# A change to a kernel

A Trainium2 kernel in raw Bass. Each change is traced through the code before it is run; then its result is given, and at the end why.

## The inputs

From the reference program:

~~~python
D_MODEL = 1024
BATCH = 1
SEQ = 2048
DEPTH = 1
DEC_BATCH = 8
DEC_SEQ = 4
PAST_LEN = 16384
PAGE_SIZE = 128
S5_WIDTH = D_MODEL // 2
S5_GROUP = 16
S5_GROUPS = S5_WIDTH // S5_GROUP
S5_STATE = 64
GLA_HEADS = 4
GLA_KEY_WIDTH = D_MODEL // 4
GLA_VAL_WIDTH = D_MODEL // 2
GLA_DK = GLA_KEY_WIDTH // GLA_HEADS
GLA_DV = GLA_VAL_WIDTH // GLA_HEADS
GLA_GATE_RANK = 16
GLA_TAU = 16.0
GLA_CHUNK = 64
D_FF = 4 * D_MODEL
EPS = 1e-6
OFF_U = 0
OFF_Q = OFF_U + S5_WIDTH
OFF_K = OFF_Q + GLA_KEY_WIDTH
OFF_V = OFF_K + GLA_KEY_WIDTH
OFF_R = OFF_V + GLA_VAL_WIDTH
OFF_A = OFF_R + GLA_VAL_WIDTH
OFF_GS = OFF_A + GLA_GATE_RANK
OFF_GG = OFF_GS + D_MODEL
IN_WIDTH = OFF_GG + D_MODEL
kernel_name = "s5_gla_gated_hybrid_step"
_drawn_inputs = setup_inputs
def setup_inputs(seed: int = 0) -> dict:
    key = jax.random.key(seed)
    ks = jax.random.split(key, 32)
    f32 = jnp.float32
    nrm = lambda i, shape, scale: jax.random.normal(ks[i], shape, f32) * scale
    n_idx = jnp.arange(S5_STATE, dtype=f32)[None, :]
    return {
        "x_prompt": nrm(0, (BATCH, SEQ, D_MODEL), 1.0),
        "x_sample": nrm(1, (DEC_BATCH, DEC_SEQ, D_MODEL), 1.0),
        "state_s5_re": nrm(2, (DEC_BATCH, S5_GROUPS, S5_STATE), 1.0),
        "state_s5_im": nrm(3, (DEC_BATCH, S5_GROUPS, S5_STATE), 1.0),
        "state_gla": nrm(4, (DEC_BATCH, GLA_HEADS, GLA_DK, GLA_DV), 0.5),
        "g_mix": 1.0 + nrm(5, (D_MODEL,), 0.02),
        "w_in": nrm(6, (D_MODEL, IN_WIDTH), D_MODEL ** -0.5),
        "lam_re": -0.5 + nrm(7, (S5_GROUPS, S5_STATE), 0.01),
        "lam_im": jnp.pi * n_idx + nrm(8, (S5_GROUPS, S5_STATE), 0.01),
        "log_dt": jax.random.uniform(ks[9], (S5_GROUPS,), f32, math.log(1e-3), math.log(1e-1)),
        "b_re": nrm(10, (S5_GROUPS, S5_STATE, S5_GROUP), (2.0 * S5_GROUP) ** -0.5),
        "b_im": nrm(11, (S5_GROUPS, S5_STATE, S5_GROUP), (2.0 * S5_GROUP) ** -0.5),
        "c_re": nrm(12, (S5_GROUPS, S5_GROUP, S5_STATE), (2.0 * S5_STATE) ** -0.5),
        "c_im": nrm(13, (S5_GROUPS, S5_GROUP, S5_STATE), (2.0 * S5_STATE) ** -0.5),
        "d_skip": nrm(14, (S5_GROUPS, S5_GROUP), 1.0),
        "w_s5_glu": nrm(15, (S5_WIDTH, S5_WIDTH), S5_WIDTH ** -0.5),
        "w_gate_up": nrm(16, (GLA_GATE_RANK, GLA_KEY_WIDTH), GLA_GATE_RANK ** -0.5),
        "b_gate": nrm(17, (GLA_KEY_WIDTH,), 0.01),
        "g_gla_norm": 1.0 + nrm(18, (GLA_DV,), 0.02),
        "w_s5_br": nrm(19, (S5_WIDTH, D_MODEL), S5_WIDTH ** -0.5),
        "w_gla_br": nrm(20, (GLA_VAL_WIDTH, D_MODEL), GLA_VAL_WIDTH ** -0.5),
        "w_out": nrm(21, (D_MODEL, D_MODEL), D_MODEL ** -0.5),
        "g_ffn": 1.0 + nrm(22, (D_MODEL,), 0.02),
        "w_ff1": nrm(23, (D_MODEL, D_FF), D_MODEL ** -0.5),
        "w_ff2": nrm(24, (D_FF, D_MODEL), D_FF ** -0.5),
        "g_final": 1.0 + nrm(25, (D_MODEL,), 0.02),
    }
def setup_inputs(seed=0):
    import zlib
    import numpy as np
    out = dict(_drawn_inputs(seed))
    spreads = {}
    factors = {'lam_re': 4.161, 'b_gate': 8.0, 'g_gla_norm': 8.0, 'g_ffn': 3.249, 'g_final': 2.777}
    for name, (base, spread) in spreads.items():
        noise = np.random.default_rng([zlib.crc32(name.encode()), seed]).standard_normal(out[name].shape)
        drawn = base * np.exp(spread * noise) if base else spread * noise
        out[name] = jnp.asarray(drawn.astype(out[name].dtype))
    for name, factor in factors.items():
        out[name] = (out[name] * factor).astype(out[name].dtype)
    return out
~~~

## The kernel

This version passes the check below. Parts that the changes do not touch are left out, as marked.

~~~python
from contextlib import ExitStack
import concourse.bass as bass
import numpy as np
from concourse import mybir
F32 = mybir.dt.float32
F32R = mybir.dt.float32r
U8 = mybir.dt.uint8
ALU = mybir.AluOpType
ACT = mybir.ActivationFunctionType
P = 128
D_MODEL = 1024
SEQ = 2048
DEC_BATCH, DEC_SEQ = 8, 4
S5_WIDTH, S5_GROUP, S5_GROUPS, S5_STATE = 512, 16, 32, 64
HEADS, DK, DV = 4, 64, 128
RANK = 16
RANK_LO, RANK_W = 32, 48
# ... lines 18 to 20 left out
HALVES = 2
TP = SEQ // HALVES
DS = DEC_BATCH // HALVES
DT = DS * DEC_SEQ
N = TP + DT
QS = DEC_BATCH
QT = QS * DEC_SEQ
NT = [TP, TP + QT]
W = NT[1]
BLK = [[(0, 512), (512, 512)], [(0, 352), (352, 352), (704, 352)]]
NB = [len(blocks) for blocks in BLK]
WIDE = [blocks[0][1] for blocks in BLK]
KT_D = D_MODEL // P
KT_S = S5_WIDTH // P
WB = 4 * P
RING = 4
RAW = 2
J = 8
PAIRS = S5_GROUPS // 2
# ... lines 40 to 46 left out
X_PIECE = 2
# ... lines 48 to 58 left out
IT_A = 0
# ... lines 60 to 64 left out
IT_FF = IT_OUT + 4
ITERS = IT_FF + 32
# ... lines 67 to 85 left out
JOB_FIRST = []
# ... lines 87 to 94 left out
B_EACH = [[(1, 3, 1), (1, 3, 2)] * (CHUNKS // 2), [(2, 4, 2)] * CHUNKS + [(0, 2, 0)]]
# ... lines 96 to 101 left out
def b_parts(half, c, place):
    first = sum(sum(each) for each in B_EACH[half][:c]) + sum(B_EACH[half][c][:place])
# ... lines 104 to 114 left out
RT = 8 * W
A_H, A_H1, A_O, A_Z, A_M = 0, RT, 2 * RT, 3 * RT, 4 * RT
A_G = 5 * RT
# ... lines 118 to 123 left out
X_HI = [A_H, A_Z]
X_LO = [A_H1, A_O]
QKV = [A_Z, A_H1]
WORK = [A_M, A_H]
SIDE = [A_O, A_M]
S_WA, S_WH = 0, 1024
S_LOW, S_GT = 3072, [3072 + W, 0]
# ... lines 131 to 146 left out
E_JUNK, E_MS = E_ST[0], E_ST[1] + 2 * YC[1]
E_NORM = A_E
# ... lines 149 to 160 left out
NORM = [{"x": 0, "ffn": 1, "y": 3}, {"x": 2, "ffn": 4, "y": 5}]
# ... lines 162 to 166 left out
SP_X, SP_OG, SP_Z5, SP_O5, SP_MG, SP_H2, SP_ALL = 0, 8, 12, 16, 20, 28, 36
V_MIX, V_FFN, V_FIN, V_BG, V_GLA, V_SEQ = 0, 8, 16, 24, 26, 27
V_ALL = V_SEQ + DS
# ... lines 170 to 196 left out
def build(nc, xT, wpack, wa, wgu_d, vec_d, ident_d, masks_d, dmask_d, s5small, b_d, c_d, cbd_d, dcol_d,
# ... lines 198 to 203 left out
    with ExitStack() as ctx:
# ... lines 205 to 211 left out
        def sem(name):
            return ctx.enter_context(nc.semaphore(name))
        w_raw = sb("w_raw", [P, RAW, WB])
        w_hi = sb("w_hi", [P, RING, WB], F32R)
        w_lo = sb("w_lo", [P, RING, WB], F32R)
# ... lines 217 to 220 left out
        ones = sb("ones", [P, P])
        vec = sb("vec", [P, V_ALL])
# ... lines 223 to 232 left out
        eps = sb("eps", [P, 1])
# ... lines 234 to 236 left out
        ps = ctx.enter_context(nc.psum_tensor("ps", [P, 8, 512], F32))
        w_landed = [sem(f"w_landed{s}") for s in range(RAW)]
        w_split = [sem(f"w_split{s}") for s in range(RING)]
        w_used = [sem(f"w_used{s}") for s in range(RING)]
        set_read = [sem("set0_read"), sem("set1_read")]
        dense_done = sem("dense_done")
        dense_read = [sem("dense0_read"), sem("dense1_read")]
# ... lines 244 to 251 stand in the diff
        sq_ready, sq_used, ssum_ready, ms_done = sem("sq_ready"), sem("sq_used"), sem("ssum_ready"), sem("ms_done")
        ms_read, root_ready = sem("ms_read"), sem("root_ready")
        full_ready, hi_ready, split_ready = sem("full_ready"), sem("hi_ready"), sem("split_ready")
        u_pad, u_landed = sem("u_pad"), sem("u_landed")
        u_stored = [sem("u_stored0"), sem("u_stored1")]
        wa_split, low_done, low_ready, gpre_done = sem("wa_split"), sem("low_done"), sem("low_ready"), sem("gpre_done")
# ... lines 258 to 287 left out
        def ft(half, at, k=0):
            return tile(fa, half, at, k)
        def rt(half, at, k=0):
            return tile(ra, half, at, k)
        def hf(half, at, k=0):
            return tile(ra, half, at, k).bitcast(F32)
        def fv(at, n):
            return fa[:, at:at + n]
# ... lines 296 to 335 left out
        def sum_bank(n, b):
            return 3 + b if n == NORM[0]["y"] else 6 + b % 2
# ... lines 338 to 341 left out
        def _(sp):
            def gla_gate_back(half, m):
                sp.wait_ge(gg_stored[m % 2], (half * 4 + m // 2 + 1) * 16)
                sp.dma_start(ft(half, X_LO[half], m), gg_dram[m, :, 0:NT[half]]).then_inc(gg_landed[m], 16)
            def s5_gate_back(half, m):
                sp.wait_ge(gs_stored[m % 2], (half * 4 + m // 2 + 1) * 16)
                sp.dma_start(ft(half, X_HI[half], m), gs_dram[m, :, 0:NT[half]]).then_inc(gs_landed[m], 16)
            def first_gate_back(half):
                sp.wait_ge(gg_stored[0], (half * 4 + 1) * 16)
                sp.wait_ge(mul_ready, half * CHUNKS + STEPS[half])
                sp.dma_start(ft(half, A_G, 1), gg_dram[0, :, 0:NT[half]]).then_inc(gg_landed[0], 16)
            def branch_loads(half, n):
                if n == FIRST_GATE:
                    first_gate_back(half)
                elif n == 0:
                    sp.wait_ge(*job_used(half, ("gg", KT_D - 1)))
                    gla_gate_back(half, 1)
                elif n == 1:
                    m, yc = KT_S - 1, YC[half]
                    sp.wait_ge(yrow_read, (half + 1) * TWOS)
                    rows = fv(SIDE[half] + S_Y + m * S_YM[half], J * yc)
                    for j in range(J):
                        sp.dma_start(y_dram[half][m].rearrange("(g h) j c -> j h g c", h=S5_GROUP)[j],
                                     rows[j * 16:(j + 1) * 16, :].rearrange("p (g c) -> p g c", c=yc)).then_inc(yrow3_stored, 16)
                    sp.wait_ge(yrow3_stored, (half + 1) * 16 * J)
                    sp.dma_start(fv(SIDE[half] + S_Y + m * S_YM[half], J * yc), y_dram[half][m].rearrange("p j c -> p (j c)")
                                 ).then_inc(yperm_landed[m], 16)
                elif n in GATES_BACK:
                    kind, m = GATES_BACK[n]
                    for x in (m, m + 1):
                        if kind == "gg":
                            gla_gate_back(half, x)
# ... lines 374 to 381 stand in the diff
                for at in (0, RANK_LO):
                    sp.dma_start(wgu[at:at + RANK, :], wgu_d).then_inc(wgu_landed, 16)
                for dst, src in mask_floats:
                    sp.dma_start(dst, src).then_inc(masks_landed, 16)
                sp.dma_start(fv(SIDE[0] + S_WA, KT_D * P), wa).then_inc(wa_landed, 16)
                sp.dma_start(fv(B_C, 512), b_d).then_inc(bc_landed, 16)
                sp.dma_start(fv(B_C + 512, 512), c_d).then_inc(bc_landed, 16)
                sp.dma_start(fv(B_CBD, 1024), cbd_d).then_inc(cbd_landed, 16)
            for half in range(HALVES):
                for i in range(IT_FF * RING):
                    branch_loads(half, i - JOB_FIRST[JOB["bg", 0]] - RING)
                    k = i - JOB_FIRST[JOB["u", 1]] - RING - RAW
                    if half and 0 <= k < KT_D:
                        sp.wait_ge(y_ready, k + 1)
                        sp.dma_start(yT[0, :, k * N:k * N + TP], ft(0, X_HI[0], k)).then_inc(y_stored, 16)
# ... lines 397 to 399 left out
                    if g >= RAW:
                        sp.wait_ge(w_split[(g - RAW) % RING], (g - RAW) // RING + 1)
                    sp.dma_start(w_raw[:, g % RAW, :], wpack[LOADS[i]]).then_inc(w_landed[g % RAW], 16)
                with sp.Fori(IT_FF, ITERS) as it:
                    for s in range(RING):
                        sp.wait_ge(w_split[(s - RAW) % RING], half * ITERS + it + (1 if s >= RAW else 0))
# ... lines 406 to 408 left out
            for b, (c0, cn) in enumerate(BLK[half]):
                for k in range(0, KT_D, 2):
                    sp.wait_ge(y_ready, KT_D + 4 * b + k // 2 + 1)
# ... lines 412 to 414 left out
                    sp.dma_start(out[half][:, :, c0:c0 + own], y[:, :, c0:c0 + own]).then_inc(y_stored, 16)
                    if own < cn:
                        sp.dma_start(out[0][:, :, TP:N], y[:, :, N:W]).then_inc(y_stored, 16)
        @block.gpsimd
        def _(pool):
            pool.memset(zero[:, :], 0.0)
            pool.drain()
            def split(s, n):
                raw = w_raw[:, s % RAW, :]
                pool.wait_ge(w_landed[s % RAW], (n * (RING // RAW) + s // RAW + 1) * 16)
                if not isinstance(n, int):
                    pool.wait_ge(w_used[s], n)
                pool.tensor_tensor(w_hi[:, s, :], raw, zero[:, :].to_broadcast([P, WB]), ALU.subtract)
                pool.drain()
                pool.tensor_tensor(w_lo[:, s, :], raw, w_hi[:, s, :].bitcast(F32), ALU.subtract
# ... lines 430 to 436 stand in the diff
                    split(s, n)
        @block.tensor
        def _(pe):
            def set_free(half, s, stage, n):
                pe.wait_ge(set_read[s], set_count(half, s, stage, n))
            def three(out, wh, wl, h, l, first, last):
                pe.matmul(out, wh, h, start=first, stop=False)
                pe.matmul(out, wh, l, start=False, stop=False)
                return pe.matmul(out, wl, h, start=False, stop=last)
            def tiles_of(half, s, k, total, wh, wl, hi, lo):
                for b, (c0, cn) in enumerate(BLK[half]):
                    ins = three(ps[:, 3 * s + b, 0:cn], wh, wl, hi(k)[:, c0:c0 + cn], lo(k)[:, c0:c0 + cn],
                                k == 0, k == total - 1)
                return ins
            def product(half, s, blocks, hi, lo):
                for n, (place, it) in enumerate(blocks):
                    pe.wait_ge(w_split[place], it + 1)
# ... lines 454 to 456 left out
                    last.then_inc(w_used[place], 1)
            def dense(half, job, b, x, hi, lo, part=None):
                j = JOB[job]
                first, end = JOB_FIRST[j], JOB_FIRST[j + 1]
# ... lines 461 to 465 left out
                place, use = (first + x) % RING, half * ITERS + (first + x) // RING + 1
                if b == 0:
                    pe.wait_ge(w_split[place], use)
                for q in range(4):
                    k = 4 * x + q
                    if part is not None:
                        pe.wait_ge(split_ready, half * SP_ALL + part + k + 1)
                    last = three(out, w_hi[:, place, q * P:(q + 1) * P], w_lo[:, place, q * P:(q + 1) * P],
                                 hi(k)[:, c0:c0 + cn], lo(k)[:, c0:c0 + cn], k == 0, k == 4 * (end - first) - 1)
                if b == NB[half] - 1:
                    last.then_inc(w_used[place], 1)
                elif first + x == end - 1:
                    last.then_inc(dense_done, 1)
            def dense_block(half, job, b, hi, lo):
                for x in range(JOB_FIRST[JOB[job] + 1] - JOB_FIRST[JOB[job]]):
                    dense(half, job, b, x, hi, lo)
            def dense_tile(half, job, hi, lo):
                for b in range(NB[half]):
                    dense_block(half, job, b, hi, lo)
            def row_sums(n, squares):
                pe.wait_ge(ssum_ready, n + 1)
                for b, (c0, cn) in enumerate(BLK[NORM_HALF[n]]):
                    if b == 2 and sum_bank(n, b) == sum_bank(n, 0):
                        pe.wait_ge(ms_read, SUM_BASE[n] + 1)
                    pe.matmul(ps[:, sum_bank(n, b), 0:cn], ones[:, :], fv(squares + c0, cn), start=True, stop=True
                              ).then_inc(ms_done, 1)
            def tile_pair(half, stage, n, it, hi, lo):
# ... lines 493 to 498 stand in the diff
                    set_free(half, s, stage, 0)
                for n in range(2):
                    if alone and n == 0:
                        for s in range(2):
                            if s:
                                set_free(half, s, stage, 0)
                            pe.wait_ge(w_split[2 * s], it + 1)
                            for k in range(4):
                                pe.wait_ge(split_ready, half * SP_ALL + split + k + 1)
                                last = tiles_of(half, s, k, KT_D, w_hi[:, 2 * s, k * P:(k + 1) * P],
                                                w_lo[:, 2 * s, k * P:(k + 1) * P], hi, lo)
                            last.then_inc(w_used[2 * s], 1)
                        if between:
                            between()
                        continue
                    for s in range(2):
# ... lines 515 to 527 stand in the diff
                            last = tiles_of(half, s, k, KT_D, w_hi[:, place, q * P:(q + 1) * P],
                                            w_lo[:, place, q * P:(q + 1) * P], hi, lo)
                            if q == 3:
                                last.then_inc(w_used[place], 1)
                    if between and n == 0:
                        between()
# ... lines 534 to 560 left out
            def values(half, m):
                pe.wait_ge(*block_read(half, ("v", m), NB[half] - 1))
                if m >= 2:
                    pe.wait_ge(vt_ready, half * HEADS + m - 1)
                elif half == 0 and m == 0:
                    pe.wait_ge(t_ready, J)
                    pe.wait_ge(p_ready, PAIRS // 2)
                set_free(half, m % 2, "out", 0)
                stage, bank = SIDE[half] + S_STAGE[m % 2], 3 * (m % 2)
                for c in range(CHUNKS):
                    last = pe.transpose(ps[:, bank + c // 4, c % 4 * DV:(c % 4 + 1) * DV], fv(stage + c * C, C), ident[:, :])
                if half:
                    last = pe.transpose(ps[0:QT, bank + 2, 0:DV], fv(stage + TP, QT), ident[:, :])
                last.then_inc(vt_done, 1)
# ... lines 575 to 724 left out
            def last_sums(half, b):
                n, (c0, cn) = NORM[half]["y"], BLK[half][b]
                out = ps[:, LAST_SUM[b], 0:cn]
                pe.wait_ge(ssum_ready, n + b + 1)
                pe.matmul(out, ones[:, :], ft(half, WORK[half])[:, c0:c0 + cn], start=True, stop=False)
                pe.wait_ge(last_sq, RING * (b + 1))
                pe.matmul(out, ones[:, :], ft(half, WORK[half], KT_D - 1)[:, c0:c0 + cn], start=False, stop=True
                          ).then_inc(ms_done, 1)
            def ff_last(half):
                g, hb = FF_GROUPS - 1, X_LO[half]
                hi, lo = (lambda k: rt(half, hb, k)), (lambda k: rt(half, hb, 4 + k))
# ... lines 736 to 740 left out
                pe.wait_ge(ms_read, SUM_BASE[NORM[half]["ffn"] + 1])
                for b, (c0, cn) in enumerate(BLK[half]):
                    for x in range(RING):
                        if b == 0:
                            if x == RING - 1:
                                set_free(half, 1, "ff", ff_set(g, "down") + LAST // 2)
                            pe.wait_ge(w_split[x], half * ITERS + IT_FF + ff_it(g, "down") + 2)
                        elif b == 2:
                            pe.wait_ge(last_read, x + 1)
                            if x == LAST_SUM[0]:
                                pe.wait_ge(ms_read, SUM_BASE[NORM[half]["y"]] + 1)
# ... lines 752 to 759 left out
            def gate_products(half):
                pe.wait_ge(low_ready, half + 1)
                pe.wait_ge(wgu_landed, 32)
                if half:
                    pe.wait_ge(ms_read, SUM_BASE[NORM[half - 1]["y"] + 1])
                for t in range(2):
                    s = 1 - t
                    set_free(half, s, "gate", 0)
                    for b, (c0, cn) in enumerate(BLK[half]):
                        low = SIDE[half] + S_LOW + c0
# ... lines 770 to 772 left out
            def low_rank(half):
                set_free(half, 0, "gate", 0)
                pe.wait_ge(wa_split, half + 1)
                for k in range(KT_D):
                    at = SIDE[half] + S_WH + k * RANK_W
                    both, high = ra[:, at:at + RANK_W], ra[:, at:at + RANK]
                    hi, lo = rt(half, X_HI[half], k), rt(half, X_LO[half], k)
                    for b, (c0, cn) in enumerate(BLK[half]):
                        def times_hi():
                            return pe.matmul(ps[0:RANK_W, b, 0:cn], both, hi[:, c0:c0 + cn], start=k == 0, stop=k == KT_D - 1)
                        if k < KT_D - 1:
                            times_hi()
                        pe.matmul(ps[0:RANK, b, 0:cn], high, lo[:, c0:c0 + cn], start=False, stop=False)
                        if k == KT_D - 1:
                            last = times_hi()
                last.then_inc(low_done, 1)
# ... lines 789 to 798 stand in the diff
                    set_free(half, 1, "gate", 0)
                    row_sums(NORM[half - 1]["y"], QKV[half] + Q_V)
                dense_tile(half, ("k", 1), x_hi, x_lo)
                low_rank(half)
                dense_tile(half, ("u", 0), x_hi, x_lo)
                gate_products(half)
                for m in range(1, KT_S):
                    dense_tile(half, ("u", m), x_hi, x_lo)
                dense_tile(half, ("v", 0), x_hi, x_lo)
# ... lines 808 to 905 left out
                if half + 1 < HALVES:
                    pe.wait_ge(ms_read, SUM_BASE[NORM[half]["ffn"] + 1])
# ... lines 908 to 911 left out
        def _(act):
            def evac(half, s, dst, func=ACT.Copy, **kw):
                return act.activation(cols(half, dst), psum_cols(half, s), func, **kw)
            def block_used(half, place, it):
                act.wait_ge(w_used[place], half * ITERS + it + 1)
# ... lines 917 to 921 left out
            def evac_block(half, job, b, dst, func=ACT.Copy, **kw):
                block_done(half, job, b)
                c0, cn = BLK[half][b]
                act.activation(dst[:, c0:c0 + cn], ps[:, block_bank(half, job, b), 0:cn], func, **kw
                               ).then_inc(block_read(half, job, b)[0], 1)
            def evac_tile(half, job, dst, func=ACT.Copy, **kw):
                for b in range(NB[half]):
                    evac_block(half, job, b, dst, func, **kw)
            def tile_read(half, job):
                act.wait_ge(*block_read(half, job, NB[half] - 2))
                act.wait_ge(*block_read(half, job, NB[half] - 1))
            def norm_root(n, at):
                half = NORM_HALF[n]
                for b, (c0, cn) in enumerate(BLK[half]):
                    act.wait_ge(ms_done, SUM_BASE[n] + b + 1)
                    act.activation(ft(half, at)[:, c0:c0 + cn], ps[:, sum_bank(n, b), 0:cn], ACT.Ln, bias=eps[:, :],
# ... lines 938 to 945 stand in the diff
                for k in range(0, KT_D, X_PIECE):
                    dst = fv(X_LO[half] + k * W, X_PIECE * W).rearrange("p (k n) -> p k n", n=W)
                    def src(h):
                        return xT[h, :, k * N:(k + X_PIECE) * N].rearrange("p (k n) -> p k n", n=N)
# ... lines 950 to 957 stand in the diff
                if half:
# ... lines 959 to 976 stand in the diff
                job = ("u", m)
                if m >= 2:
                    act.wait_ge(u_stored[m % 2], (half * 2 + m // 2) * 16)
                for b, (c0, cn) in enumerate(BLK[half]):
                    block_done(half, job, b)
                    pn, src = min(cn, TP - c0), ps[:, block_bank(half, job, b), 0:cn]
                    last = act.activation(up[:, :, c0 // J:(c0 + pn) // J], src[:, 0:pn].rearrange("p (c j) -> p j c", j=J),
                                          ACT.Copy)
                    if pn < cn:
                        dec = src[:, pn:cn].rearrange("p (q j) -> p j q", j=DEC_SEQ)
                        act.activation(up[:, 0:DEC_SEQ, NC:NC + QS], dec, ACT.Copy)
                        last = act.activation(up[:, DEC_SEQ:J, NC + QS:uc], dec, ACT.Copy)
# ... lines 989 to 1007 left out
            def low_rank_out(half):
                act.wait_ge(low_done, half + 1)
                act.activation(cols(half, fa[0:RANK_W, SIDE[half] + S_LOW:SIDE[half] + S_LOW + NT[half]]),
                               psum_cols(half, 0)[0:RANK_W], ACT.Copy).then_inc(low_ready, 1)
# ... lines 1012 to 1035 left out
            def s5_pairs_out(x):
# ... lines 1037 to 1039 left out
                act.activation(fv(P_STAGE[x // 4] + 512 * (x % 4), 512), ps[:, 4 + x % 2, :], ACT.Copy).then_inc(p_ready, 1)
# ... lines 1041 to 1119 left out
            def outs_read(half, c):
# ... lines 1121 to 1124 left out
                for h in range(HEADS):
                    x, junk = E_MS + c * HEADS + h, E_JUNK + h * DV
                    src = (ps[0:L, 4 + h % 2, 256 + h // 2 * DV:256 + (h // 2 + 1) * DV] if dec
# ... lines 1128 to 1187 left out
            def s5(half):
# ... lines 1189 to 1209 left out
                for t in range(PAIRS):
                    if t % 2 == 0:
# ... lines 1212 to 1214 left out
                        act.activation(fv(SIDE[half] + S_Y + t // CR * S_YM[half] + t % CR * 2 * yc, 4 * yc).rearrange("p (g c) -> p g c", g=4),
                                       ps[:, 0:4, 0:yc], ACT.Copy).then_inc(yrow_read, 1)
# ... lines 1217 to 1227 left out
                    for h in range(HEADS):
                        if t == OG_HIGH[h]:
                            act.wait_ge(ocols_read, PARTS_BASE[half] + PARTS[half])
                            act.activation(rt(half, QKV[half] + Q_V, h), r_tile(half, h), ACT.Copy).then_inc(hi_ready, 1)
# ... lines 1232 to 1237 left out
            def branches(half):
                for m in range(KT_S):
# ... lines 1240 to 1250 left out
                    act.activation(rt(half, QKV[half], m), ft(half, WORK[half], m), ACT.Copy).then_inc(hi_ready, 1)
                def gate(m):
                    act.wait_ge(gs_landed[m], (half + 1) * 16)
                    act.activation(ft(half, X_HI[half], m), ft(half, X_HI[half], m), ACT.Sigmoid).then_inc(gs_ready, 1)
                for m in range(KT_S):
                    if m >= 2:
                        act.wait_ge(full_ready, full_count(half, SP_O5 + m - 1))
# ... lines 1258 to 1263 left out
                for m in range(KT_D):
                    act.wait_ge(full_ready, full_count(half, SP_MG + m + 1))
                    act.activation(rt(half, WORK[half], m), ft(half, X_LO[half], m), ACT.Copy).then_inc(hi_ready, 1)
                    residual_load(half, m)
            def out_and_ff(half):
                for k in range(KT_D):
                    act.wait_ge(set_read[k % 2], set_count(half, k % 2, "out", k // 2 + 1))
                    act.activation(rt(half, QKV[half], k), ft(half, X_HI[half], k), ACT.Copy, scale=vec[:, V_FFN + k:V_FFN + k + 1]
                                   ).then_inc(hi_ready, 1)
                    if k >= 2:
                        act.wait_ge(sq_used, NORM_USED[half]["ffn"] + k - 1)
                    act.activation(ft(half, A_G, min(k, 1)), ft(half, X_HI[half], k), ACT.Square).then_inc(sq_ready, 1)
# ... lines 1276 to 1290 left out
                for k in range(LAST):
                    act.wait_ge(set_read[k % 2], (half + 1) * SET_TOTAL[k % 2] - 3 + k // 2)
                    act.activation(ft(half, WORK[half], k), ft(half, X_HI[half], k), ACT.Square).then_inc(sq_ready, 1)
                def root_block(b):
                    n, (c0, cn) = NORM[half]["y"], BLK[half][b]
                    root = ft(half, E_NORM)[:, c0:c0 + cn]
                    act.wait_ge(ms_done, SUM_BASE[n] + b + 1)
                    act.activation(root, ps[:, LAST_SUM[b], 0:cn], ACT.Ln, bias=eps[:, :], scale=1.0 / D_MODEL
                                   ).then_inc(ms_read, 1)
                    act.drain()
                    act.activation(root, root, ACT.Exp, scale=-0.5).then_inc(root_ready, 1)
                for b, (c0, cn) in enumerate(BLK[half]):
                    if b:
                        root_block(b - 1)
                    for x in range(RING):
                        act.wait_ge(last_read, RING * b + x + 1)
                        act.activation(ft(half, WORK[half], LAST + x)[:, c0:c0 + cn],
                                       ft(half, X_HI[half], LAST + x)[:, c0:c0 + cn], ACT.Square).then_inc(last_sq, 1)
                root_block(NB[half] - 1)
            act.dma_start(sml[:, 0:3, :], s5small).then_inc(s5in_landed, 16)
            act.dma_start(vec[:, :], vec_d).then_inc(vec_landed, 16)
            first_input()
# ... lines 1313 to 1319 stand in the diff
            act.activation(fv(E_SINH, ANGLES * PAIRS), fv(E_TT, ANGLES * PAIRS), ACT.Sin, scale=0.5).then_inc(trig_out, 1)
            for half in range(HALVES):
                if half:
                    block_used(half - 1, 3, ITERS - 1)
                    act.dma_start(fv(SIDE[half] + S_WA, KT_D * P), wa).then_inc(wa_landed, 16)
                    for s in range(2):
                        act.wait_ge(set_read[s], half * SET_TOTAL[s])
                    for k in range(KT_D):
                        if k >= 4:
                            act.wait_ge(sq_used, NORM_USED[half - 1]["y"] + k - 3)
                        act.activation(ft(half - 1, QKV[half] + Q_V, 0 if k == 0 else 1 + (k - 1) % 3),
                                       ft(half - 1, X_HI[half - 1], k),
                                       ACT.Square).then_inc(sq_ready, 1)
# ... lines 1333 to 1335 left out
                for s in range(2):
                    block_used(half, 2 * s + 1, IT_A)
                    evac(half, s, ft(half, QKV[half], s), scale=DK ** -0.5).then_inc(set_read[s], 1)
# ... lines 1339 to 1391 left out
        def _(dve):
            def tt(out, a, b, op):
                return dve.tensor_tensor(out, a, b, op)
            def block_used(half, place, it):
                dve.wait_ge(w_used[place], half * ITERS + it + 1)
# ... lines 1397 to 1401 left out
            def low_part(half, n, full, hi, lo):
                dve.wait_ge(hi_ready, half * SP_ALL + n + 1)
                tt(lo, full, hi, ALU.subtract).then_inc(split_ready, 1)
            def norm_add(n, total, square, k):
                dve.wait_ge(sq_ready, n * KT_D + k + 1)
                if k:
                    dve.drain()
                    last = tt(total, total, square, ALU.add)
                    if k == KT_D - 1:
                        last.then_inc(ssum_ready, 1)
                    return last
            def norm_root(n, at):
                dve.wait_ge(root_ready, n + 1)
            def norm_scale(half, src, full, gain, root, k):
                return dve.scalar_tensor_tensor(ft(half, full, k), ft(half, src, k), vec[:, gain + k:gain + k + 1], ft(half, root),
                                                ALU.mult, ALU.mult)
# ... lines 1418 to 1424 stand in the diff
                for k in range(KT_D):
                    norm_scale(half, X_HI[half], X_HI[half], V_FIN, E_NORM, k).then_inc(y_ready, 1)
            def angle(x, at, n=1):
                return fv(at + PAIRS * x, PAIRS * n)
            def trig_angles():
                s = small
# ... lines 1431 to 1654 left out
            def weights(half, dec, some, diagonal):
# ... lines 1656 to 1660 left out
                for l in some:
# ... lines 1662 to 1665 left out
                    src = ps[0:L, bank:bank + 2, col:col + L].rearrange("p a (b s) -> p a b s", s=s)
                    if l == NL - 1:
                        out = att.rearrange("p (a t b two) -> p a t b two", a=2, t=2, two=2)[:, :, :, :, 1]
                        m = mk[0:L, x * 2 * L:(x + 1) * 2 * L].rearrange("p (a t b) -> p a t b", a=2, t=2)
                        src = own[:, :, :, L:L + L // 2]
# ... lines 1671 to 1723 left out
            def s5_two(half, x):
# ... lines 1725 to 1734 left out
                def W(q, a, n):
# ... lines 1736 to 1778 left out
            def norm_rows(half):
                dve.wait_ge(oroot_ready, half + 1)
                for c in range(STEPS[half]):
                    L, at = QT if c == CHUNKS else C, v_chunk(half, c)
                    o = fa[0:L, at:at + HEADS * DV].rearrange("p (h n) -> p h n", h=HEADS)
                    root = fa[0:L, E_MS + c * HEADS:E_MS + (c + 1) * HEADS]
# ... lines 1785 to 1836 left out
            def branches(half):
# ... lines 1838 to 1852 left out
                def add_block(m, b):
                    (c0, cn), x, y = BLK[half][b], ft(half, X_HI[half], m), ft(half, X_LO[half], m)
                    last = tt(y[:, c0:c0 + cn], y[:, c0:c0 + cn], x[:, c0:c0 + cn], ALU.add)
                    if b == NB[half] - 1:
                        last.then_inc(full_ready, 1)
                def merge_low_block(m, b):
                    (c0, cn), y, hi, lo = (BLK[half][b], ft(half, X_LO[half], m), hf(half, WORK[half], m),
                                           rt(half, X_LO[half], m))
                    dve.wait_ge(hi_ready, half * SP_ALL + SP_MG + m + 1)
                    last = tt(lo[:, c0:c0 + cn], y[:, c0:c0 + cn], hi[:, c0:c0 + cn], ALU.subtract)
                    if b == NB[half] - 1:
                        last.then_inc(split_ready, 1)
# ... lines 1865 to 1879 left out
                for m in range(KT_S):
                    dve.wait_ge(*block_read(half, ("glu", m), NB[half] - 2))
                    dve.wait_ge(*block_read(half, ("glu", m), NB[half] - 1))
                    tt(ft(half, WORK[half], m), ft(half, WORK[half], m), ft(half, A_G, m % 2), ALU.mult).then_inc(full_ready, 1)
# ... lines 1884 to 1907 left out
            def add_tile(half, s, dst):
                tt(cols(half, dst), cols(half, dst), psum_cols(half, s), ALU.add).then_inc(set_read[s], 1)
            def hidden(half, g, par):
                for q in range(4):
# ... lines 1912 to 1919 left out
                    tt(rt(half, hb, 4 + q), r, hf(half, hb, q), ALU.subtract).then_inc(hidden_split, 1)
            def output_tile(half, g, m):
                block_used(half, m % RING, IT_FF + ff_it(g, "down") + m // RING)
                add_tile(half, m % 2, ft(half, X_HI[half], m))
            def outputs(half, g):
                for m in range(KT_D):
                    output_tile(half, g, m)
            dve.memset(eps[:, :], EPS)
            dve.memset(wgu[:, :], 0.0)
# ... lines 1929 to 1950 stand in the diff
                    for x, l in enumerate(DEC_LEVELS + [NL]):
                        L = C if l == NL else C // 2
                        src = fa[0:QT, A_M + l * 256:A_M + l * 256 + 4 * L].rearrange("p (a n) -> p a n", a=4)
                        n = QT * L // C
                        dve.tensor_copy(dmask[:, 2 * QT * x:2 * QT * x + 4 * n].rearrange("p (a n) -> p a n", a=4), src[:, :, 0:n])
                    unit = ident[0:QT, 0:QT].rearrange("p (s n) -> p s n", n=DEC_SEQ)
                    tt(seq_rows[:, :], unit[:, :, 0], unit[:, :, 1], ALU.add)
                    for n in range(2, DEC_SEQ):
                        dve.drain()
                        tt(seq_rows[:, :], seq_rows[:, :], unit[:, :, n], ALU.add)
# ... lines 1961 to 2000 left out
                for m in range(KT_D + 1):
# ... lines 2002 to 2004 left out
                    if m:
                        k = m - 1
                        dve.wait_ge(hi_ready, half * SP_ALL + SP_H2 + k + 1)
                        dve.scalar_tensor_tensor(rt(half, SIDE[half], k), ft(half, X_HI[half], k), vec[:, V_FFN + k:V_FFN + k + 1],
                                                 hf(half, QKV[half], k), ALU.mult, ALU.subtract).then_inc(split_ready, 1)
# ... lines 2010 to 2019 left out
                if half + 1 == HALVES:
                    outputs(half, FF_GROUPS - 2)
                    total = ft(half, WORK[half])
# ... lines 2023 to 2033 left out
                    def scale_block(b, tiles):
                        c0, cn = BLK[half][b]
                        dve.wait_ge(root_ready, NORM[half]["y"] + b + 1)
# ... lines 2037 to 2070 left out
def lay_out(a):
# ... lines 2072 to 2084 left out
    u_v, r, low, gs, gg = (w_in[:, offs[0]:offs[4]], w_in[:, offs[4]:offs[5]], w_in[:, offs[5]:offs[6]],
# ... lines 2086 to 2102 left out
    vec = np.zeros((P, V_ALL), f)
# ... lines 2104 to 2144 left out
def kernel(**inputs):
# ... lines 2146 to 2158 left out
    sp = got["s5_prompt"].reshape(2, S5_STATE, 2, PAIRS).transpose(2, 3, 0, 1).reshape(2, 1, S5_GROUPS, S5_STATE)
# ... lines 2160 to 2165 left out
~~~

## The check

Each version is built for the chip and then run in the instruction-level simulator with its race detector on. The run must end, and the outputs must be finite and agree with the reference within bounds. A version can fail by a data race, a semaphore race, a deadlock, NaN or inf, wrong values, a read of memory that it has not written, or a refusal by the build. The simulator fills memory that was never written with NaN and refuses most reads of bytes that still belong to an earlier tile. The race detector takes semaphore waits and drains, with what follows from them, as order. Queue order serves between TensorE's matmuls and transposes, except in the row-tile case below; on another engine it does not order a compute instruction's write after an earlier compute instruction's read, whatever the distance. It also counts as data races, when nothing orders them, two engines on one PSUM bank and 32-partition quadrant, reads included; two matmuls from different row tiles of one tiling mode into one bank and quadrant; and two Pool instructions in which different Q7 cores both read or both write the same 16 partitions, the cores being counted from each operand's start partition. A wait on an engine's compute instruction covers its earlier compute instructions. Most reads of SBUF or PSUM bytes last written under another tensor's name are refused, padding included.

## Change 1, to the kernel above

~~~diff
--- before.py
+++ after.py
@@ -244,8 +244,9 @@
         const_landed, s5in_landed, bc_landed, cbd_landed = (sem("const_landed"), sem("s5in_landed"),
                                                             sem("bc_landed"), sem("cbd_landed"))
         masks_landed = sem("masks_landed")
-        x_landed = [sem(f"x_landed{k}") for k in range(KT_D)]
+        x_landed = {k: sem(f"x_landed{k}") for k in range(0, KT_D, X_PIECE)}
         vec_landed = sem("vec_landed")
+        first_sq, first_sum, first_root = sem("first_sq"), sem("first_sum"), sem("first_root")
         first_full, first_hi, first_split = sem("first_full"), sem("first_hi"), sem("first_split")
         res_landed, wa_landed = sem("res_landed"), sem("wa_landed")
         ones_ready, wgu_landed = sem("ones_ready"), sem("wgu_landed")
@@ -374,8 +375,8 @@
                         else:
                             s5_gate_back(half, x)
             def first_loads():
-                for landed in x_landed:
-                    sp.wait_ge(landed, 16)
+                for landed in x_landed.values():
+                    sp.wait_ge(landed, 32)
                 for dst, src in consts:
                     sp.dma_start(dst, src).then_inc(const_landed, 16)
                 sp.wait_ge(ones_ready, 1)
@@ -430,7 +431,7 @@
                                    ).then_inc(w_split[s], 1)
             for s in range(RING):
                 if s == 1:
-                    pool.wait_ge(ssum_ready, 1)
+                    pool.wait_ge(first_sum, 1)
                 split(s, 0)
             with pool.Fori(1, HALVES * ITERS) as n:
                 for s in range(RING):
@@ -493,6 +494,27 @@
                 for s in range(2):
                     set_free(half, s, stage, n)
                     product(half, s, [(2 * s, it), (2 * s + 1, it)], hi, lo)
+            def first_products(hi, lo):
+                n = NORM[0]["x"]
+                def block_sums(b):
+                    c0, cn = BLK[0][b]
+                    pe.wait_ge(ssum_ready if b else first_sum, 1)
+                    pe.matmul(ps[:, sum_bank(n, b), 0:cn], ones[:, :], fv(X_HI[0] + c0, cn), start=True, stop=True
+                              ).then_inc(ms_done, 1)
+                block_sums(0)
+                for b, (c0, cn) in enumerate(BLK[0]):
+                    for k in range(KT_D):
+                        pe.wait_ge(split_ready if b else first_split, k + 1)
+                        for s in range(2):
+                            place, q = 2 * s + k // 4, k % 4
+                            if b == 0 and q == 0:
+                                pe.wait_ge(w_split[place], IT_A + 1)
+                            last = three(ps[:, 3 * s + b, 0:cn], w_hi[:, place, q * P:(q + 1) * P], w_lo[:, place, q * P:(q + 1) * P],
+                                         hi(k)[:, c0:c0 + cn], lo(k)[:, c0:c0 + cn], k == 0, k == KT_D - 1)
+                            if b and q == 3:
+                                last.then_inc(w_used[place], 1)
+                        if b == 0 and k == 5:
+                            block_sums(1)
             def first_pair(half, stage, it, split, hi, lo, between=None):
                 alone = split == SP_H2 or (split == SP_X and half > 0)
                 for s in range(1 if alone else 2):
@@ -515,13 +537,6 @@
                         pe.wait_ge(w_split[2 * s + n], it + 1)
                     for q in range(4):
                         k = 4 * n + q
-                        if half == 0 and split == SP_X and k == 0:
-                            for b, (c0, cn) in enumerate(BLK[0]):
-                                pe.wait_ge(split_ready if b else first_split, 1)
-                                for s in range(2):
-                                    three(ps[:, 3 * s + b, 0:cn], w_hi[:, 2 * s, 0:P], w_lo[:, 2 * s, 0:P],
-                                          hi(0)[:, c0:c0 + cn], lo(0)[:, c0:c0 + cn], True, False)
-                            continue
                         pe.wait_ge(split_ready, half * SP_ALL + split + k + 1)
                         for s in range(2):
                             place = 2 * s + n
@@ -789,10 +804,11 @@
             pe.wait_ge(ones_ready, 1)
             for half in range(HALVES):
                 x_hi, x_lo = (lambda k: rt(half, X_HI[half], k)), (lambda k: rt(half, X_LO[half], k))
-                if half == 0:
-                    row_sums(NORM[0]["x"], X_HI[0])
+                if half:
+                    first_pair(half, "q", half * ITERS + IT_A, SP_X, x_hi, x_lo)
+                else:
+                    first_products(x_hi, x_lo)
                     pe.wait_ge(const_landed, 16 * len(consts))
-                first_pair(half, "q", half * ITERS + IT_A, SP_X, x_hi, x_lo)
                 pe.wait_ge(ms_read, SUM_BASE[NORM[half]["x"] + 1])
                 dense_tile(half, ("k", 0), x_hi, x_lo)
                 if half:
@@ -938,8 +954,8 @@
                                    scale=1.0 / D_MODEL).then_inc(ms_read, 1)
                 act.drain()
                 act.activation(ft(half, at), ft(half, at), ACT.Exp, scale=-0.5).then_inc(root_ready, 1)
-            def high_parts(half, first, count, src, dst, start=0):
-                for k in range(start, count):
+            def high_parts(half, first, count, src, dst):
+                for k in range(count):
                     act.wait_ge(full_ready, full_count(half, first + k + 1))
                     act.activation(rt(half, dst, k), ft(half, src, k), ACT.Copy).then_inc(hi_ready, 1)
             def input_load(half):
@@ -950,8 +966,44 @@
                     act.dma_start(dst[:, :, 0:N], src(half)).then_inc(x_landed[k], 16)
                     act.dma_start(dst[:, :, N:W], src(0)[:, :, TP:N]).then_inc(x_landed[k], 16)
             def first_input():
+                for c0, cn in BLK[0]:
+                    for k, landed in x_landed.items():
+                        dst = fv(X_LO[0] + k * W, X_PIECE * W).rearrange("p (k n) -> p k n", n=W)
+                        src = xT[0, :, k * N:(k + X_PIECE) * N].rearrange("p (k n) -> p k n", n=N)
+                        act.dma_start(dst[:, :, c0:c0 + cn], src[:, :, c0:c0 + cn]).then_inc(landed, 16)
+            def first_norm():
+                (a0, an), (b0, bn) = BLK[0]
+                def square(k, c0, cn):
+                    return act.activation(ft(0, X_HI[0], k)[:, c0:c0 + cn], ft(0, X_LO[0], k)[:, c0:c0 + cn], ACT.Square)
+                def root(b, c0, cn):
+                    out = ft(0, A_G)[:, c0:c0 + cn]
+                    act.wait_ge(ms_done, b + 1)
+                    act.activation(out, ps[:, sum_bank(NORM[0]["x"], b), 0:cn], ACT.Ln, bias=eps[:, :], scale=1.0 / D_MODEL
+                                   ).then_inc(ms_read, 1)
+                    act.drain()
+                    return act.activation(out, out, ACT.Exp, scale=-0.5)
+                def high(k, c0, cn):
+                    return act.activation(rt(0, X_HI[0], k)[:, c0:c0 + cn], ft(0, X_LO[0], k)[:, c0:c0 + cn], ACT.Copy)
                 for k in range(KT_D):
-                    act.dma_start(ft(0, X_LO[0], k), xT[0, :, k * N:k * N + TP]).then_inc(x_landed[k], 16)
+                    if k in x_landed:
+                        act.wait_ge(x_landed[k], 16)
+                    square(k, a0, an).then_inc(first_sq, 1)
+                for k in range(4):
+                    if k in x_landed:
+                        act.wait_ge(x_landed[k], 32)
+                    square(k, b0, bn).then_inc(sq_ready, 1)
+                root(0, a0, an).then_inc(first_root, 1)
+                for k in range(KT_D):
+                    act.wait_ge(first_full, k + 1)
+                    high(k, a0, an).then_inc(first_hi, 1)
+                    if k < 4:
+                        if k + 4 in x_landed:
+                            act.wait_ge(x_landed[k + 4], 32)
+                        square(k + 4, b0, bn).then_inc(sq_ready, 1)
+                root(1, b0, bn).then_inc(root_ready, 1)
+                for k in range(KT_D):
+                    act.wait_ge(full_ready, k + 1)
+                    high(k, b0, bn).then_inc(hi_ready, 1)
             def residual_load(half, m):
                 x, w = ft(half, X_HI[half], m), min(NT[half], N)
                 act.dma_start(x[:, 0:w], xT[half, :, m * N:m * N + w]).then_inc(res_landed, 16)
@@ -959,18 +1011,11 @@
                     act.dma_start(x[:, N:W], xT[0, :, m * N + TP:(m + 1) * N]).then_inc(res_landed, 16)
             def input_norm(half):
                 for k in range(KT_D):
-                    if half == 0:
-                        act.wait_ge(x_landed[k], 16)
-                    elif k % X_PIECE == 0:
-                        act.wait_ge(x_landed[k], 32 + (16 if half else 0))
+                    if k in x_landed:
+                        act.wait_ge(x_landed[k], 32 + 32)
                     act.activation(ft(half, X_HI[half], k), ft(half, X_LO[half], k), ACT.Square).then_inc(sq_ready, 1)
                 norm_root(NORM[half]["x"], A_G)
-                if half == 0:
-                    for b, (c0, cn) in enumerate(BLK[0]):
-                        act.wait_ge(full_ready if b else first_full, 1)
-                        act.activation(rt(0, X_HI[0])[:, c0:c0 + cn], ft(0, X_LO[0])[:, c0:c0 + cn], ACT.Copy
-                                       ).then_inc(hi_ready if b else first_hi, 1)
-                high_parts(half, SP_X, KT_D, X_LO[half], X_HI[half], 1 if half == 0 else 0)
+                high_parts(half, SP_X, KT_D, X_LO[half], X_HI[half])
             def u_tile(half, m):
                 at, uc = SIDE[half] + S_UP[m % 2], UC[half]
                 up = fv(at, J * uc).rearrange("p (j c) -> p j c", j=J)
@@ -1313,7 +1358,7 @@
             act.wait_ge(s5in_landed, 16)
             act.wait_ge(ones_ready, 1)
             act.activation(small("dt"), small("logdt"), ACT.Exp).then_inc(dt_ready, 1)
-            input_norm(0)
+            first_norm()
             act.wait_ge(trig_in, 1)
             act.activation(small("mag"), small("lrdt"), ACT.Exp)
             act.activation(fv(E_SIN, ANGLES * PAIRS), fv(E_TT, ANGLES * PAIRS), ACT.Sin)
@@ -1418,7 +1463,7 @@
             def input_tile(half, k):
                 if k < KT_D:
                     norm_scale(half, X_LO[half], X_LO[half], V_MIX, A_G, k).then_inc(full_ready, 1)
-                if k > (1 if half == 0 else 0):
+                if k:
                     low_part(half, SP_X + k - 1, ft(half, X_LO[half], k - 1), hf(half, X_HI[half], k - 1), rt(half, X_LO[half], k - 1))
             def output_scale(half):
                 norm_root(NORM[half]["y"], E_NORM)
@@ -1929,22 +1974,46 @@
             dve.memset(ones[:, :], 1.0).then_inc(ones_ready, 1)
             for half in range(HALVES):
                 if half == 0:
-                    for k in range(KT_D):
-                        norm_add(NORM[0]["x"], ft(0, X_HI[0]), ft(0, X_HI[0], k), k)
+                    (a0, an), (b0, bn) = BLK[0]
+                    def add(k, c0, cn):
+                        total = ft(0, X_HI[0])[:, c0:c0 + cn]
+                        dve.drain()
+                        return tt(total, total, ft(0, X_HI[0], k)[:, c0:c0 + cn], ALU.add)
+                    def scale(k, c0, cn):
+                        x = ft(0, X_LO[0], k)[:, c0:c0 + cn]
+                        return dve.scalar_tensor_tensor(x, x, vec[:, V_MIX + k:V_MIX + k + 1], ft(0, A_G)[:, c0:c0 + cn],
+                                                        ALU.mult, ALU.mult)
+                    def low(k, c0, cn):
+                        return tt(rt(0, X_LO[0], k)[:, c0:c0 + cn], ft(0, X_LO[0], k)[:, c0:c0 + cn],
+                                  hf(0, X_HI[0], k)[:, c0:c0 + cn], ALU.subtract)
+                    for k in range(1, KT_D):
+                        dve.wait_ge(first_sq, k + 1)
+                        last = add(k, a0, an)
+                    last.then_inc(first_sum, 1)
+                    for k in range(1, 4):
+                        dve.wait_ge(sq_ready, k + 1)
+                        add(k, b0, bn)
                     trig_angles()
-                    norm_root(NORM[0]["x"], A_G)
                     dve.wait_ge(vec_landed, 16)
-                    x, x_hi, x_lo, root = ft(0, X_LO[0]), hf(0, X_HI[0]), rt(0, X_LO[0]), ft(0, A_G)
-                    for b, (c0, cn) in enumerate(BLK[0]):
-                        dve.scalar_tensor_tensor(x[:, c0:c0 + cn], x[:, c0:c0 + cn], vec[:, V_MIX:V_MIX + 1],
-                                                 root[:, c0:c0 + cn], ALU.mult, ALU.mult
-                                                 ).then_inc(full_ready if b else first_full, 1)
-                    for b, (c0, cn) in enumerate(BLK[0]):
-                        dve.wait_ge(hi_ready if b else first_hi, 1)
-                        tt(x_lo[:, c0:c0 + cn], x[:, c0:c0 + cn], x_hi[:, c0:c0 + cn], ALU.subtract
-                           ).then_inc(split_ready if b else first_split, 1)
-                    for k in range(1, KT_D + 1):
-                        input_tile(0, k)
+                    dve.wait_ge(first_root, 1)
+                    for k in range(KT_D + 1):
+                        if k < KT_D:
+                            scale(k, a0, an).then_inc(first_full, 1)
+                        if k:
+                            dve.wait_ge(first_hi, k)
+                            low(k - 1, a0, an).then_inc(first_split, 1)
+                        if 1 <= k <= 4:
+                            dve.wait_ge(sq_ready, k + 4)
+                            last = add(k + 3, b0, bn)
+                            if k == 4:
+                                last.then_inc(ssum_ready, 1)
+                    dve.wait_ge(root_ready, 1)
+                    for k in range(KT_D + 1):
+                        if k < KT_D:
+                            scale(k, b0, bn).then_inc(full_ready, 1)
+                        if k:
+                            dve.wait_ge(hi_ready, k)
+                            low(k - 1, b0, bn).then_inc(split_ready, 1)
                     dve.wait_ge(const_landed, 16 * len(consts))
                     dve.wait_ge(masks_landed, 16 * len(mask_floats))
                     dve.tensor_copy(masks[:, :], fv(A_M, NL * 256 + 512))
~~~

### Trace

1. The hunks, in order.
 - Semaphores: `x_landed` becomes a dict over k = 0, 2, 4, 6. New are `first_sq`, `first_sum`, `first_root`.
 - SP `first_loads`: each of the four `x_landed` is awaited at 32.
 - Pool: the place 1 split waits on `first_sum`.
 - PE: `first_products` adds banks 0, 1, 3, 4 and sum banks 6, 7. The `k == 0` special case leaves `first_pair`, and the half loop picks between the two.
 - ACT: `high_parts` loses `start`. `first_input` loads two tiles per DMA, block by block. `first_norm` is new. `input_norm` waits for 64.
 - DVE: `input_tile` changes its threshold, and the half 0 norm is rewritten by block.

2. Shapes of the loads. `BLK[0]` is (0,512), (512,512), and N = 1024 + 16 = 1040. For k = 0 the source is `xT[0, :, 0:2080]`, viewed as two rows of 1040, with columns 0:512 and then 512:1024 taken. The destination has pitch W = 1056 and the same columns. For k = 6 the source ends at 8320 = 8·N. Source and destination agree, and each copy starts on 128 partitions. The two blocks cover disjoint bytes of `X_LO[0]`.

3. Who meets the first landing wait? `first_input` runs `for c0, cn in BLK[0]` outside `for k, landed in x_landed.items()`. ACT therefore issues eight DMAs: block 0 for k = 0, 2, 4, 6, then block 1 for the same four. Each ends in `.then_inc(landed, 16)`. So `x_landed[0]` is raised by DMA 1 (tiles 0 and 1, columns 0:512) and by DMA 5 (the same tiles, columns 512:1024). No wait stands between them in `first_input`.
 The first consumer is `act.wait_ge(x_landed[k], 16)` in `first_norm`, followed by `square(k, a0, an)`. Is that 16 necessarily DMA 1's? Under the Trainium skill's DMA page (Bandwidth & Descriptors), one DMA's increments come from up to 16 engines that finish independently. It warns that with two DMAs in flight on one semaphore, a wait for the first multiple can pass before the first has fully landed, because the second's early completions fill the count. For example, 12 engines of DMA 1 and 4 of DMA 5 give 16 while four engines of DMA 1 are still writing.

4. Does another line order DMA 5 after that wait? `first_input()` is called in full before ACT reaches `first_norm()`; the waits printed between them (`s5in_landed`, `ones_ready`) follow the issue of all eight DMAs. Issue order on the ACT queue gives no completion order. The waits at 32 in `first_loads` and in the second square loop take both increments and are sound, but they come elsewhere or later than the wait at 16. The same fault holds for k = 2, 4, 6: DMAs 2, 3, 4 against DMAs 6, 7, 8. In the old code each `x_landed[k]` had one DMA before its wait for 16, so this ambiguity is new.

5. The half 1 count: the first input leaves 32 on each of the four, and `input_load` adds 16 + 16, so 64 means all four DMAs. That count is sound.

6. Do the new handshakes cycle? ACT squares block 0 (`first_sq` to 8), then squares k = 0..3 of block 1 (`sq_ready` to 4). DVE adds k = 1..7 and raises `first_sum`. PE then raises `ms_done` to 1, and ACT's root raises `first_root`.
 In the DVE loop at k = 1: scale 1 makes `first_full` 2, `low(0)` needs `first_hi` 1, then `sq_ready` 5 is needed. ACT supplies high 0 and then square 4.
 At k = 4: `sq_ready` 8 comes after high 3, which needs `first_full` 4, and 5 is already there. DVE raises `ssum_ready`.
 PE at k = 5 needs `first_split` 6. DVE gets there after only `first_hi` 6, which ACT gives without PE. PE then makes `ms_done` 2. ACT's `root(1)` follows high 7, which needs `first_full` 8. No cycle appears.

7. Totals for half 0: `sq_ready` 4 + 4 = 8, `ssum_ready` 1, `ms_done` 2, `ms_read` 2, `root_ready` 1, and `full_ready`, `hi_ready`, `split_ready` 8 each. These match the former totals. In `first_products`, the `b and q == 3` increment fires once per place: at k = 3 for places 0 and 2, at k = 7 for 1 and 3. The final product of each place in block 1 follows its block 0 product in queue order.

8. Overwrites of the squares. `high(k, a0, an)` replaces block 0 squares only after `first_full`, which follows `first_root`, which follows `ms_done` 1. By then PE has read the total and DVE's additions are complete. Block 1 has the same chain through `root_ready` and `ms_done` 2. Each in-place total has a `dve.drain()` before it. `low(k-1)` reads the scaled tile after `first_hi` k, which ACT raises only after waiting for `first_full` k, so that read-after-write is closed.

9. PSUM: products use banks 0 and 3, then 1 and 4. The sums sit in 6 and 7. ACT reads 6 after `ms_done` 1 and 7 after `ms_done` 2, and PE waits for `ms_read` 2 before its next writes there in `dense_tile`, so PE writes neither during its read. Block 0's first writer in each product bank has `start=True` at k = 0, and so has block 1's.

10. Other neighbours. Weight places: PE waits for `w_split` at `b == 0 and q == 0`, k = 0 for places 0 and 2, k = 4 for 1 and 3. Pool needs only `first_sum` for places 1 to 3, and SP's weight loads need only the landed input. The Sin scratch (`E_TT`) addresses are left out, so its overlap cannot be judged here.

11. Weighing. The waits, counts, banks and overwrites of the new pipeline hold in the printed lines. The fault is step 3: a wait for 16 on a semaphore with two unordered DMAs of 16 in flight, before anything downstream is consumed. It is in the issue structure itself, on every schedule. The stale read of `X_LO[0]` is its possible consequence and ranks below it. The forecast is a semaphore race on `x_landed[0]`.

Verdict before the run: it fails with a semaphore race (chance of passing: 5 in 100).

### Result

The version failed with a semaphore race.

~~~text
SemaphoreRace: Activation (I-17201) waits for semaphore $120 x_landed0 >= 16, which can be met by Activation (I-17189) (incremented it to 16) and also by Activation (I-17193) (incremented it to 32): on hardware the wait may pass after either.
~~~

## Trying a fix

Step 3 found it: I-17201 is the wait at 16 before `square(0, a0, an)`, I-17189 the block 0 load raising `x_landed0` to 16, I-17193 the block 1 load raising it to 32. Each block needs its own semaphore, for k = 2, 4, 6 too.

~~~diff
--- before.py
+++ after.py
@@ -246,4 +246,5 @@
         masks_landed = sem("masks_landed")
         x_landed = {k: sem(f"x_landed{k}") for k in range(0, KT_D, X_PIECE)}
+        x_rest = {k: sem(f"x_rest{k}") for k in x_landed}
         vec_landed = sem("vec_landed")
         first_sq, first_sum, first_root = sem("first_sq"), sem("first_sum"), sem("first_root")
@@ -376,6 +377,6 @@
                             s5_gate_back(half, x)
             def first_loads():
-                for landed in x_landed.values():
-                    sp.wait_ge(landed, 32)
+                for landed in (*x_landed.values(), *x_rest.values()):
+                    sp.wait_ge(landed, 16)
                 for dst, src in consts:
                     sp.dma_start(dst, src).then_inc(const_landed, 16)
@@ -968,5 +969,5 @@
             def first_input():
                 for c0, cn in BLK[0]:
-                    for k, landed in x_landed.items():
+                    for k, landed in (x_rest if c0 else x_landed).items():
                         dst = fv(X_LO[0] + k * W, X_PIECE * W).rearrange("p (k n) -> p k n", n=W)
                         src = xT[0, :, k * N:(k + X_PIECE) * N].rearrange("p (k n) -> p k n", n=N)
@@ -991,5 +992,5 @@
                 for k in range(4):
                     if k in x_landed:
-                        act.wait_ge(x_landed[k], 32)
+                        act.wait_ge(x_rest[k], 16)
                     square(k, b0, bn).then_inc(sq_ready, 1)
                 root(0, a0, an).then_inc(first_root, 1)
@@ -999,5 +1000,5 @@
                     if k < 4:
                         if k + 4 in x_landed:
-                            act.wait_ge(x_landed[k + 4], 32)
+                            act.wait_ge(x_rest[k + 4], 16)
                         square(k + 4, b0, bn).then_inc(sq_ready, 1)
                 root(1, b0, bn).then_inc(root_ready, 1)
@@ -1013,5 +1014,5 @@
                 for k in range(KT_D):
                     if k in x_landed:
-                        act.wait_ge(x_landed[k], 32 + 32)
+                        act.wait_ge(x_landed[k], 32 + 16)
                     act.activation(ft(half, X_HI[half], k), ft(half, X_LO[half], k), ACT.Square).then_inc(sq_ready, 1)
                 norm_root(NORM[half]["x"], A_G)
~~~

Each wait at 16 now counts one DMA, and the early block 0 start stays. `input_load` adds 32 to the first 16, so half 1 waits for 48, as before the change. Four more semaphores make three above the passing kernel, likely within the 256 on the core, of which some are reserved. The main risk is a second fault in the new pipeline that the first one hid, for instance around the left-out scratch addresses. Chance of passing: 85 in 100.

The patched version passed the check.

The pass confirms that the wait at 16 was the fault and that no second one stood behind it in the check. The patch cures it: each block's load has its own count. It gives up nothing of the change, since all eight loads are still issued without a wait between them. The four added semaphores were accepted by the build. The patched version was not run on a chip.

## Why change 1 failed

The deciding rule is in the message and in the Trainium skill's page "DMA: Bandwidth & Descriptors". Increments of two DMAs in flight on one semaphore can make up 16 between them before the first DMA has landed.

Before the change, each `x_landed[k]` had a single DMA ahead of the wait at 16, and that protected these lines.

A chip would be harmed: ACT could square bytes of `X_LO[0]` not yet landed. The page records stale partitions measured on trn2 in such a case. This kernel on a chip: not run.

The trace in hindsight. Step 3 decided it, with step 4 excluding any wait between the loads.

Step 10 says "Pool needs only `first_sum`" for places 1 to 3. `split` also waits for `w_landed`. It says SP's weight loads "need only the landed input", but SP also waits for `ones_ready`, and for `w_split` once g >= RAW.

Step 10 left the `E_TT` overlap open, its addresses being left out. The pass of the patched version shows that the checker finds no fault there.

To carry over. When one load is cut into pieces so that work can start on the first, check every partial-count wait on a semaphore that a later piece also raises. The later piece's increments are safe if they are ordered after that wait, or after the increments that the wait counts; here they were ordered after neither. A wait for the total of everything issued is sound; a wait for the first 16 of 32 is not, unless one of those orders holds.
